# A change to a kernel

A Trainium2 kernel in raw Bass. Each change is traced through the code before it is run; then its result is given, and at the end why.

## The inputs

From the reference program:

~~~python
D_MODEL = 1024
BATCH = 1
SEQ = 256
DEPTH = 2
DEC_BATCH = 8
DEC_SEQ = 4
PAST_LEN = 1024
PAGE_SIZE = 128
N_EVEN = (DEPTH + 1) // 2
N_ODD = DEPTH // 2
HD_A = 64
D_A = D_MODEL // 2
H_A = D_A // HD_A
MOBA_BLOCK = 256
MOBA_TOPK = 3
Q_CHUNK = 16
N_BUCKETS = 32
MAX_DISTANCE = 128
C_CONV = D_MODEL // 2
CONV_W = 31
D_IN_EVEN = 3 * D_A + 2 * C_CONV
D_MIX_EVEN = D_A + C_CONV
D_GM = D_MODEL
GM_CHUNK = 128
G_C = 8
CG = D_GM // G_C
N_MEM = 256
H_X = 4
HD_X = D_MODEL // H_X
N_EXPERTS = 16
N_GROUPS = 4
EPG = N_EXPERTS // N_GROUPS
TOP_K = 2
D_FF = 512
ALPHA = (2 * DEPTH) ** 0.25
BETA = (8 * DEPTH) ** -0.25
LN_EPS = 1e-5
kernel_name = 'hybrid_moba_conv_gmlp_moe_decoder_step'
~~~

The reference program's inputs, by name, type and shape:

~~~text
x_prompt: float32 [1, 256, 1024]
x_sample: float32 [8, 4, 1024]
cache_k: float32 [1, 80, 128, 8, 64]
cache_v: float32 [1, 80, 128, 8, 64]
state_conv: float32 [1, 8, 30, 512]
cache_mem_k: float32 [2, 8, 256, 4, 256]
cache_mem_v: float32 [2, 8, 256, 4, 256]
page_table: int32 [8, 8]
mem_prompt: float32 [1, 256, 1024]
rel_bias: float32 [32, 8]
w_in_even: float32 [1, 1024, 2560]
conv_w: float32 [1, 31, 512]
conv_b: float32 [1, 512]
conv_ln_g: float32 [1, 512]
conv_ln_b: float32 [1, 512]
w_out_even: float32 [1, 1024, 1024]
w_in_odd: float32 [1, 1024, 2048]
sgu_ln_g: float32 [1, 1024]
sgu_ln_b: float32 [1, 1024]
sgu_w: float32 [1, 8, 128, 128]
sgu_b: float32 [1, 8, 128]
w_out_odd: float32 [1, 1024, 1024]
w_xq: float32 [2, 1024, 1024]
w_xkv: float32 [2, 1024, 2048]
w_xo: float32 [2, 1024, 1024]
w_router: float32 [1024, 16]
router_bias: float32 [16]
w_exp_gate: float32 [2, 16, 1024, 512]
w_exp_up: float32 [2, 16, 1024, 512]
w_exp_down: float32 [2, 16, 512, 1024]
ln_g: float32 [2, 3, 1024]
ln_b: float32 [2, 3, 1024]
~~~

## The kernel

This version passes the check below. Parts that the changes do not touch are left out, as marked.

~~~python
from contextlib import ExitStack
import numpy as np
import concourse.bass as bass
from concourse import mybir
ALU = mybir.AluOpType
ACT = mybir.ActivationFunctionType
X = mybir.AxisListType.X
F32 = mybir.dt.float32
I32 = mybir.dt.int32
BF16 = mybir.dt.bfloat16
P = 128
D = 1024
SEQ = 256
DB, DS = 8, 4
NTOK = SEQ + DB * DS
S0 = SEQ
DEPTH = 2
# ... lines 18 to 22 left out
NB_BUCKET, MAXDIST = 32, 128
NMEM, HX, HDX = 256, 4, 256
NE, NG, EPG, DFF = 16, 4, 4, 512
FT = D // P
ALPHA = (2 * DEPTH) ** 0.25
EPS = 1e-5
# ... lines 29 to 31 left out
KSTEPS, XSTEPS = 16, 8
PROMPT_SCORES_AFTER, PROMPT_VALUES_AFTER, MEMORY_VALUES_AFTER = 1, 10, 5
UNIT = 8 * 512
WARM, WARM_V = 32, 22
# ... lines 36 to 51 stand in the diff
    n = np.maximum(n, 0)
    half = NB_BUCKET // 2
    nf = np.maximum(n, 1).astype(np.float32)
    large = half + (np.log(nf / np.float32(half)) / np.float32(np.log(MAXDIST / half))
                    * np.float32(NB_BUCKET - half)).astype(np.int32)
    return np.where(n < half, n, np.minimum(large, NB_BUCKET - 1))
def shape_constants():
    c = np.zeros((P, NCONST), np.float32)
    c[:, C_ID:C_ID + P] = np.eye(P)
    row = np.arange(P)
    b4, q = row // 32, row % 4
    for g in range(2):
        for b in range(DB):
            for j in range(DS):
                seen = (b == 4 * g + b4) & (j <= q)
                c[:, C_OWN + 32 * g + 4 * b + j] = np.where(seen, 0.0, NEG)
    c[:, C_IDX:C_IDX + 4] = np.arange(1, 5)
    c[:, C_FIRST:C_FIRST + 4] = np.arange(4, 0, -1)
    e = np.arange(4)
    c[:, C_TRI:C_TRI + 16] = (e[None, :] < e[:, None]).astype(np.float32).reshape(-1)
    c[:, C_BEFORE:C_BEFORE + P] = row[:, None] < row[None, :]
    c[:, C_ONCE:C_ONCE + 48] = 1
    c[32:, C_ONCE + 32:C_ONCE + 48] = 0
    c[:, C_LIMIT:C_LIMIT + NFURTHER] = CAP * np.arange(1, NFURTHER + 1) + 0.5
    c[:, C_PLACE:C_PLACE + NE] = CAP * np.arange(NE)
    r = np.arange(32)
# ... lines 78 to 84 stand in the diff
        t[32 * j + bucket(n)[n >= 0], T_OH4 + np.arange(380)[n >= 0]] = 1
        k = np.arange(PAST)
        t[32 * j + bucket(PAST + j - k), T_OHS + k] = 1
        for b in range(DB):
            for i in range(j + 1):
                t[32 * j + bucket(np.array(j - i)), T_OHS + PAST + 4 * b + i] = 1
# ... lines 91 to 204 left out
def build(nc, x_prompt, x_sample, cache_k, cache_v, state_conv, cache_mem_k, cache_mem_v, page_table,
# ... lines 206 to 211 left out
    UIDX = {u: i for i, u in enumerate(units)}
    tiles = tile_order()
    TIDX = {(s, i): n for n, (s, i, _) in enumerate(tiles)}
# ... lines 215 to 221 left out
    with ExitStack() as ctx:
        def sb(name, shape, dt=F32):
            return ctx.enter_context(nc.sbuf_tensor(name, shape, dt))
        def sem(name):
            return ctx.enter_context(nc.semaphore(name))
# ... lines 227 to 234 left out
        cst = sb("cst", [P, NCONST])
# ... lines 236 to 244 left out
        acc = ctx.enter_context(nc.psum_tensor("acc", [P, NACC, 512], F32))
        psS = ctx.enter_context(nc.psum_tensor("psS", [P, 2, 512], F32))
        psN = ctx.enter_context(nc.psum_tensor("psN", [P, 512], F32))
        psV = ctx.enter_context(nc.psum_tensor("psV", [P, 512], F32))
# ... lines 249 to 258 left out
        ident = cst[:, C_ID:C_ID + P]
# ... lines 260 to 264 left out
        BIAS = view(4096, 8, 384)
# ... lines 266 to 278 left out
        PTP = view(16248, 2, 384)
# ... lines 280 to 295 left out
        PX = view(8192, 8, 256)
        XPT = view(10240, 2, 512)
# ... lines 298 to 301 left out
        YA = view(3072, 3, 1024)
        YB_OF = [view(8192, 3, 1024), view(12800, 3, 1024)]
# ... lines 304 to 311 left out
        WT = view(11766, 2, 3)
        IDX = arena[:, 11772:11778].bitcast(I32).rearrange("p (a b) -> p a b", b=3)
        LASTF = view(11778, 1)
# ... lines 315 to 318 left out
        LATEF, LATEI = view(11847, 1), arena[:, 11846:11847].bitcast(I32)
        STATS = view(11848, 3, 2, 6)
# ... lines 321 to 325 left out
        PAIR = view(12272, 6, CAP)
# ... lines 327 to 332 left out
        ABOVE = view(11264, NE - FIXED, NE - FIXED)
# ... lines 334 to 352 left out
        rows_of = [P, P, DB * DS]
        def dram(name, *shape):
            return nc.dram_tensor(name, shape, F32, kind="Internal").ap()
        by_slot = dram("by_slot", NROW, D)
# ... lines 357 to 419 left out
        down_used = sem("down_used")
        gathered = [sem(f"gathered{t}") for t in range(3)]
        gathered_first = [sem(f"gathered_first{t}") for t in range(3)]
# ... lines 423 to 427 left out
        late_ready = sem("late_weights_ready")
        late_turned = sem("late_weights_turned")
        late_read = sem("late_weights_read")
# ... lines 431 to 436 stand in the diff
        y_done = sem("y_done")
        class Chunks:
            def __init__(self, tag):
# ... lines 440 to 451 left out
                self.down = sem(f"{tag}_down")
# ... lines 453 to 455 left out
        def matrix_done(sp, j, n):
            sp.wait_ge((gate_up_used, gate_up_used, down_used)[j], n)
# ... lines 458 to 473 left out
        def full(eng, stage, i):
            eng.wait_ge(acc_full, FILLED[TIDX[stage, i] + 1])
# ... lines 476 to 484 left out
        def evacuated(eng, stage, i):
            eng.wait_ge(*emptied_by(TIDX[stage, i]))
# ... lines 487 to 489 left out
        def owned(who, stage, n):
            return [i for i in range(n) if OWNER[TIDX[stage, i]] == who]
# ... lines 492 to 514 left out
            return place(PLACE[u])
        GAMMA, BETA = (slot(UIDX["moe", DEPTH - 1, 3 * NE - 6])[:, 1024 * n:1024 * n + 1024] for n in range(2))
        free_a, free_b = slot(UIDX["moe", DEPTH - 1, 0]), slot(UIDX["moe", DEPTH - 1, 1])
        ROWS_A, ROWS_B = (s[:, 0:3072].rearrange("p (t d) -> p t d", t=3) for s in (free_a, free_b))
# ... lines 519 to 527 stand in the diff
        for n, k in enumerate(units):
            total[PLACE[n]] += 16 * (8 if k[0] in "KV" else 4 if k[0][:3] == "mem" else 1)
            LANDED.append(total[PLACE[n]])
        def arrived(eng, u, more=0):
# ... lines 532 to 538 left out
        def turn_of(nth):
            return 2 * (nth // 3) + nth % 3
        def xr(nth):
            return 8 * turn_of(nth)
# ... lines 543 to 559 left out
        def slot_free(sp, u):
            if BEFORE[u] is None or units[BEFORE[u]][:2] != units[u][:2]:
                if PLACE[u] == WIDE:
                    full(sp, f"xtok{units[u][1]}", 5)
                elif PLACE[u] == MIXQ:
                    sp.wait_ge(router_full, units[u][1] + 1)
                elif PLACE[u] >= SLOTS:
                    full(sp, *(("memT1", 3) if units[u][1] + 1 < DEPTH else ("mktok1", 3)))
                if PLACE[u] in (ARENA_B, ARENA_C):
                    sp.wait_ge(out_mem, 32 * (units[u][1] + 1))
# ... lines 570 to 574 left out
            elif k[0] in ("V", "memV"):
                sp.wait_ge(values_used, 4 * k[1] + k[2] + 1 if k[0] == "V" else 8 + 4 * k[1] + 2 * k[2] + k[3] + 1)
# ... lines 577 to 580 left out
        def _(sp):
            sp.dma_start(xtok[:, 0:2, :], x_prompt[0].rearrange("(t p) d -> p t d", p=P)).then_inc(in_x, 16)
            sp.dma_start(xtok[0:32, 2, :], x_sample.rearrange("b s d -> (b s) d")).then_inc(in_x, 16)
            sp.dma_start(pages[:, :], page_table.rearrange("(a b) n -> a (b n)", a=1)).then_inc(in_pages, 16)
            def mat(w, n):
                return w[:, 512 * n:512 * n + 512].rearrange("(k p) n -> p k n", p=P)
            def load(u, dst8):
                kind = units[u]
                s = unit_in[PLACE[u]]
                if kind[0] in "KV":
                    cache = cache_k if kind[0] == "K" else cache_v
                    _, g, c = kind
                    for b4 in range(4):
                        for t in range(2):
                            at = (4 * g + b4) * NPAGE + 2 * c + t
                            page = sp.value_load(pages[0:1, at:at + 1], min_val=0, max_val=NPHYS - 1)
                            sp.dma_start(dst8[:, 2 * b4 + t, :],
                                         cache[0, bass.ds(page, 1)].rearrange("a t h d -> (a t) (h d)")).then_inc(s, 16)
                    return
                if kind[0] == "memK":
                    _, l, g, h = kind
                    d4 = slot(u).rearrange("p (b t n) -> p b t n", b=4, t=2)
                    for b4 in range(4):
                        rows = cache_mem_k[l, 4 * g + b4].rearrange("(t p) h d -> p t (h d)", p=P)
                        sp.dma_start(d4[:, b4], rows[:, :, 512 * h:512 * h + 512]).then_inc(s, 16)
                    return
                if kind[0] == "memV":
                    _, l, g, t = kind
                    d4 = slot(u).rearrange("p (b n) -> p b n", b=4)
                    for b4 in range(4):
                        rows = cache_mem_v[l, 4 * g + b4].rearrange("(t p) h d -> p t (h d)", p=P)
                        sp.dma_start(d4[:, b4], rows[:, t, :]).then_inc(s, 16)
# ... lines 613 to 621 left out
                sp.dma_start(dst8, src).then_inc(s, 16)
            u = 0
            while u < len(units):
                if units[u] == ("K", 0, 0):
                    sp.wait_ge(in_pages, 16)
                if u == UIDX["V", 0, 0] + SLOTS:
                    sp.wait_ge(kt_read, KSTEPS)
                    sp.dma_start(memtok[0], mem_prompt[0].rearrange("(t p) d -> p t d", p=P)).then_inc(mem_in[0], 16)
                if units[u][0] != "moe":
                    slot_free(sp, u)
# ... lines 632 to 635 left out
                def experts_in(i, first, n):
                    for j in range(3 * n):
                        if first:
                            slot_free(sp, u + j)
                            e, at = j // 3, u + j
                        else:
                            at = u + 12 + j
                            if j % 3 == 0:
                                e = sp.value_load(ORDERI[0:1, bass.ds(FIXED + 3 * i + j // 3, 1)], min_val=FIXED, max_val=NE - 1)
                            matrix_done(sp, j % 3, NE * l + 2 + 3 * i + j // 3)
                        w = (w_exp_gate, w_exp_up, w_exp_down)[j % 3]
                        if j % 3 < 2:
                            sp.dma_start(slot(at), w[l, bass.ds(e, 1)].rearrange("a (p k) n -> p (a k n)", k=8))\
                              .then_inc(unit_in[PLACE[at]], 16)
                        else:
                            sp.dma_start(slot(at).rearrange("p (h n) -> p h n", h=2),
                                         w[l, bass.ds(e, 1)].rearrange("a (h p j) n -> p (a h) (j n)", h=2, j=2))\
                              .then_inc(unit_in[PLACE[at]], 16)
                experts_in(0, True, FIXED)
                sp.wait_ge(steps_ready, l + 1)
                with sp.Fori(0, (NE - 4) // 3) as i:
                    experts_in(i, False, 3)
# ... lines 658 to 663 stand in the diff
                sp.wait_ge(y_done, t + 1)
                sp.dma_start(y_prompt[0, P * t:P * t + P], ROWS_A[:, t, :]).then_inc(out_y, 16)
            sp.wait_ge(y_done, 3)
            sp.dma_start(y_sample.rearrange("b s d -> (b s) d"), ROWS_A[0:32, 2, :]).then_inc(out_y, 16)
            sp.wait_ge(out_y, 48)
        @block.tensor
        def _(pe):
            def mm(out, lhsT, rhs, first, last):
                return pe.matmul(out, lhsT, rhs, start=first, stop=last)
# ... lines 673 to 932 left out
            def token_sums(l):
                nth = 3 * l + 1
                pe.wait_ge(router_weights, l + 1)
                mm(SHIFT, ones_d[:, :], wrt_b[:, :], True, True)
                for t, r in enumerate(rows_of):
                    for k in range(8):
                        if t == 0:
                            if k < 6:
                                pe.wait_ge(centered, 3 * turn_of(nth) + k // 2 + 1)
# ... lines 942 to 948 left out
            def cross(l):
                nth = 3 * l + 1
# ... lines 951 to 1062 left out
            def turn_h(S, c):
                pe.wait_ge(S.h, c + 1)
                for j in range(2):
                    last = pe.transpose(psN[:, P * j:P * j + P], H.rearrange("p (c j) -> p j c", j=2)[:, j, :], ident)
                last.then_inc(S.turned, 1)
            def down(S, c, Wd):
                pe.wait_ge(S.y, c + 1)
                pe.wait_ge(S.ht, c + 1)
                for k in range(4):
                    for q in range(4):
                        last = mm(psV[32 * q:32 * q + 32, 0:256], HT[:, k % 2, 32 * (k // 2):32 * (k // 2) + 32],
                                  Wd[:, k, 256 * q:256 * q + 256], k == 0, k == 3)
                return last.then_inc(S.down, 1)
            def fetch(S, c, bank, later):
# ... lines 1077 to 1079 left out
                for t, r in enumerate(rows_of):
# ... lines 1081 to 1084 left out
            def turn_x(S, c, bank):
                pe.wait_ge(S.split, c + 1)
                for j in range(2):
                    last = pe.transpose(bank[:, P * j:P * j + P], XR[:, P * j:P * j + P], ident)
                last.then_inc(S.x_turned, 1)
            def mark(bank, signal):
                mm(bank[0:32, 511:512], ident[:, 0:32], ident[:, 0:1], True, True).then_inc(signal, 1)
            def late_weights_turned():
                pe.wait_ge(late_ready, KEEP)
# ... lines 1094 to 1104 stand in the diff
                    r = rows_of[t]
                    bank_free(pe, f"xtok{l}", i)
                    for f in range(4):
                        pe.wait_ge(x_ready, xr(3 * l + 1) + 4 * half + f + 1)
                        last = pe.transpose(ACC(f"xtok{l}", i)[0:r, P * f:P * f + P], xT[:, 4 * half + f, P * t:P * t + r], ident)
# ... lines 1110 to 1112 left out
                bank_free(pe, f"rank{l}", 0)
                R = ACC(f"rank{l}", 0)
                mm(R[:, 0:48], cst[:, C_BEFORE:C_BEFORE + P], MASK.rearrange("p t e -> p (t e)"), True, False)
# ... lines 1116 to 1128 left out
                def expert(e, n, i, last=None):
# ... lines 1130 to 1133 left out
                    else:
                        extra = pe.value_load(STEPI[0:1, bass.ds(2 * n, 1)], min_val=0, max_val=NFURTHER)
                        first = pe.value_load(STEPI[0:1, bass.ds(2 * n + 1, 1)], min_val=0, max_val=NCHUNK - 1)
                    turn_h(S, first)
                    expert_in(e, 2, i)
                    with pe.If(extra > 0):
                        with pe.Fori(0, extra) as j:
# ... lines 1141 to 1144 left out
                            down(S, c, Wd)
# ... lines 1146 to 1160 left out
                    else:
                        with pe.If(i < last):
                            on()
                        if l + 1 == DEPTH:
# ... lines 1165 to 1171 stand in the diff
                to_split, to_turn, to_mark = psS[:, 1, :], acc[:, spare_bank(l, 0), :], acc[:, spare_bank(l, 1), :]
                Wg, Wu, _ = matrices(0)
                fetch(S, 0, to_split, False)
                turn_x(S, 0, to_turn)
                expert_in(0, 0, 0), expert_in(0, 1, 0)
                gate_and_up(S, 0, Wg, Wu)
# ... lines 1178 to 1183 stand in the diff
                with pe.Fori(0, NE // 3) as i:
                    expert(1, 3 * i + 1, i)
                    expert(2, 3 * i + 2, i)
                    expert(3, 3 * i + 3, i, NE // 3 - 1)
                if l + 1 < DEPTH:
                    memory_keys(l + 1, (2, 3))
                    memory_values(l + 1, (0, 1))
                    for f in range(8):
                        bank_free(pe, f"xf{l}", f)
                        for t, r in enumerate(rows_of):
                            if f == 0:
                                pe.wait_ge(normed, 3 * l + t + 1)
# ... lines 1196 to 1212 stand in the diff
                        project("u", UIDX["in_odd", n], xT, 4 * n, lambda k: evacuated(pe, f"xf{l - 1}", k))
                    for n in range(2):
                        project("vv", UIDX["in_odd", 2 + n], xT, 4 * n)
                    mean_of("vmean", "vv", vT)
# ... lines 1217 to 1220 left out
                    for i in range(2):
                        bank_free(pe, "wm", i)
                        for g in range(4):
                            last = pe.transpose(ACC("wm", i)[:, P * g:P * g + P], WLD[:, 4 * i + g, :], ident)
# ... lines 1225 to 1227 left out
                    for g in range(8):
                        last = mm(ACC("wbd", 0)[0:32, 32 * g:32 * g + 32], W4R[:, g].rearrange("p b t -> p (b t)"),
                                  cst[0:DS, C_REP:C_REP + 32], True, True)
                    last.then_inc(acc_full, 1)
                    for i in range(6):
                        t, half = i // 2, i % 2
                        n = P if t < 2 else 32
                        bank_free(pe, "vtok", i)
                        for f in range(4):
                            if i < 2:
                                pe.wait_ge(vn_ready, 4 * half + f + 1)
                            last = pe.transpose(ACC("vtok", i)[0:n, P * f:P * f + P],
                                                vT[:, 4 * half + f, P * t:P * t + n], ident)
# ... lines 1241 to 1327 left out
        def sample_rows(eng, who, g):
# ... lines 1329 to 1331 left out
            for f in range(4):
                for r in range(2):
                    rr = slice(64 * r, 64 * r + 64)
                    h = 2 * f + r
                    ins = copy(mixT[rr, f, S0 + 16 * g:S0 + 16 * g + 16].rearrange("p (b q) -> p b q", b=4),
                               a[rr, f, :, 4 * h:4 * h + 4])
            ins.then_inc(emptied[who], 1)
        def ptpo(eng, who, table, l=None):
            copy = copier(eng, who)
            for s, i in table:
# ... lines 1342 to 1346 left out
                if s == "pt":
                    if i >= 2:
                        full(eng, "po", i // 2 - 1)
                    ins = copy(PTP[:, i % 2, :], a[:, 0:384])
                elif s == "po":
                    ins = copy(mixT[:, i, 0:SEQ], a[:, 0:SEQ])
                elif s == "xpt":
                    if i >= 2:
                        full(eng, f"xpo{l}", i - 2)
                    ins = copy(XPT[:, i % 2, :], a)
                else:
                    ins = copy(mixT[:, 2 * i:2 * i + 2, 0:SEQ], a.rearrange("p (f q) -> p f q", f=2))
                ins.then_inc(emptied[who], 1)
        @block.vector
        def _(dve):
            steps = [0]
            def link(ins):
                steps[0] += 1
                ins.then_inc(dve_step, 1)
                dve.wait_ge(dve_step, steps[0])
            taps = [(w, f, part) for w in range(CW) for f in range(3) for part in range(2)]
            def conv_taps(n):
                for _ in range(min(n, len(taps) - done[0])):
# ... lines 1370 to 1373 left out
                    if w:
                        dve.wait_ge(conv_step, done[0] - 5)
                        ins = dve.scalar_tensor_tensor(out=y, in0=u, scalar=tap, in1=y, op0=ALU.mult, op1=ALU.add)
                    else:
                        ins = dve.tensor_scalar(y, u, tap, cparT[:, f, 31:32], ALU.mult, ALU.add)
                    ins.then_inc(conv_step, 1)
# ... lines 1380 to 1424 left out
            for i in range(4):
                full(dve, "dbias", i)
                a = ACC("dbias", i).rearrange("p (m h) -> p h m", h=8)
                ins = dve.tensor_copy(BIAS[:, :, 128 + 64 * i:192 + 64 * i], a)
                if i >= 2:
                    ins = dve.tensor_copy(BIAS[:, :, 64 * i - 128:64 * i - 64], a)
                ins.then_inc(emptied["v"], 1)
# ... lines 1432 to 1444 left out
            def sample_softmax(g):
# ... lines 1446 to 1456 left out
                dve.tensor_scalar(nb, pen, sm, None, ALU.subtract).then_inc(negmax, 1)
# ... lines 1458 to 1480 left out
            dve.tensor_tensor(SALL[:, :, 128:384], SALL[:, :, 128:384],
                              st[:, 56:64].unsqueeze(2).to_broadcast([P, 8, 256]), ALU.mult).then_inc(probs, 1)
# ... lines 1483 to 1491 left out
            def center(stage, zz, n, done, step):
                full(dve, stage, 0)
                m = ACC(stage, 0)[:, 0:NTOK].unsqueeze(1).to_broadcast([P, step, NTOK])
                for c in range(0, n, step):
                    ins = dve.tensor_tensor(zz[:, c:c + step, :], zz[:, c:c + step, :], m, ALU.subtract)
                    ins.then_inc(done if c + step < n else emptied["v"], 1)
# ... lines 1498 to 1535 left out
            def router_operands(l):
                nth = 3 * l + 1
# ... lines 1538 to 1542 left out
            def router_scores(l):
# ... lines 1544 to 1547 left out
                dve.tensor_scalar(VE[0:32, 2:3], TOKEN_VAR[0:32, 2:3], EPS, None, ALU.add).then_inc(router_var, 1)
# ... lines 1549 to 1560 left out
            for l in range(DEPTH):
# ... lines 1562 to 1620 left out
                dve.tensor_tensor(PX, PX, st[:, 48:56].unsqueeze(2).to_broadcast([P, 8, 256]), ALU.mult).then_inc(probs, 1)
# ... lines 1622 to 1630 left out
                def mem_rows(g):
                    dve.wait_ge(values_used, 8 + 4 * l + 2 * g + 2)
                    dve.tensor_copy(XPV[:, 1, :], psN[:, :]).then_inc(xpv_ready, 1)
                    for half in range(2):
                        full(dve, f"xpvt{l}{g}", half)
                        a = ACC(f"xpvt{l}{g}", half).rearrange("p (f b c) -> p f b c", f=4, b=4)
                        for f in range(4):
                            h = 2 * half + f // 2
                            ins = dve.tensor_copy(mixT[:, 4 * half + f, S0 + 16 * g:S0 + 16 * g + 16].rearrange("p (b q) -> p b q", b=4),
                                                  a[:, f, :, 4 * h:4 * h + 4])
                        ins.then_inc(emptied["v"], 1)
# ... lines 1642 to 1686 left out
                link(dve.tensor_tensor(v3, v3, cst[:, C_FIRST:C_FIRST + 4].unsqueeze(1).to_broadcast([P, 3, 4]), ALU.mult))
                link(dve.tensor_reduce(mx, v3, X, ALU.max))
                link(dve.tensor_tensor(b3, v3, mx.unsqueeze(2).to_broadcast([P, 3, 4]), ALU.is_equal))
                link(dve.tensor_tensor(top.rearrange("p (g e) -> p g e", e=4), top.rearrange("p (g e) -> p g e", e=4),
                                       best.unsqueeze(2).to_broadcast([P, 12, 4]), ALU.mult))
                once = cst[:, C_ONCE:C_ONCE + 48].rearrange("p (t e) -> p t e", t=3)
                dve.tensor_tensor(MASK, top.rearrange("p (t e) -> p t e", t=3), once, ALU.mult).then_inc(comb_ready, 1)
                full(dve, f"rank{l}", 0)
                R = ACC(f"rank{l}", 0)
                S = chunks[l]
                seq = cst[:, C_SEQ:C_SEQ + CAP].unsqueeze(1).to_broadcast([P, 3, CAP])
                dve.tensor_tensor(PAIR[:, 0:3, :], R[:, 0:48].rearrange("p (t e) -> p t e", t=3)[:, :, 0:1].to_broadcast([P, 3, CAP]),
                                  seq, ALU.is_equal).then_inc(S.match, 1)
                dve.wait_ge(S.match, 1)
                dve.tensor_tensor(G, PAIR[:, 0:3, :], MASK[:, :, 0:1].to_broadcast([P, 3, CAP]), ALU.mult).then_inc(S.picked, 1)
                dve.wait_ge(totals_ready, l + 1)
                limits = cst[:, C_LIMIT:C_LIMIT + NFURTHER].unsqueeze(1).to_broadcast([P, NE, NFURTHER])
                link(dve.tensor_tensor(OVER, TOTALS.unsqueeze(2).to_broadcast([P, NE, NFURTHER]), limits, ALU.is_gt))
# ... lines 1705 to 1707 left out
                many = NE - FIXED
                link(dve.scalar_tensor_tensor(out=KEY, in0=MORE, scalar=float(CAP * NE), in1=cst[:, C_PLACE:C_PLACE + NE],
                                              op0=ALU.mult, op1=ALU.subtract))
                link(dve.tensor_tensor(ABOVE, KEY[:, FIXED:].unsqueeze(1).to_broadcast([P, many, many]),
                                       KEY[:, FIXED:].unsqueeze(2).to_broadcast([P, many, many]), ALU.is_gt))
                link(dve.tensor_reduce(HEAVIER, ABOVE, X, ALU.add))
                dve.tensor_copy(PLACED[:, 0:FIXED], cst[:, C_SEQ:C_SEQ + FIXED])
# ... lines 1715 to 1721 stand in the diff
                                       PLACED.unsqueeze(2).to_broadcast([P, NE, NE]), ALU.is_lt))
                link(dve.tensor_tensor(SQUARE, SQUARE, EACH.unsqueeze(1).to_broadcast([P, NE, NE]), ALU.mult))
                link(dve.tensor_reduce(BASE, SQUARE, X, ALU.add))
                dve.scalar_tensor_tensor(out=POS, in0=BASE.unsqueeze(1).to_broadcast([P, 3, NE]), scalar=float(CAP),
                                         in1=R[:, 0:48].rearrange("p (t e) -> p t e", t=3), op0=ALU.mult, op1=ALU.add)\
                    .then_inc(emptied["v"], 1)
                evacuated(dve, f"rank{l}", 0)
# ... lines 1729 to 1731 left out
                dve.tensor_scalar(SLOTNO, cst[:, C_SEQ:C_SEQ + CAP], float(CAP), None, ALU.add).then_inc(S.seq, 1)
                link(dve.tensor_tensor(ROW[:, 1, :], ROW[:, 1, :], ROW[:, 0, :], ALU.subtract))
                def pick(c):
                    dve.wait_ge(S.seq, c)
                    dve.tensor_tensor(PAIR, ROW.rearrange("p a t -> p (a t)").unsqueeze(2).to_broadcast([P, 6, CAP]),
                                      SLOTNO.unsqueeze(1).to_broadcast([P, 6, CAP]), ALU.is_equal).then_inc(S.match, 1)
                    dve.wait_ge(S.match, c + 1)
                    dve.wait_ge(S.fetched, c)
                    dve.tensor_tensor(G, PAIR[:, 0:3, :], PAIR[:, 3:6, :], ALU.add).then_inc(S.picked, 1)
                    dve.tensor_scalar(SLOTNO, SLOTNO, float(CAP), None, ALU.add).then_inc(S.seq, 1)
                def hidden(c):
                    dve.wait_ge(S.silu, c + 1)
                    dve.tensor_tensor(H[64:128, :], SG[64:128, :], psS[64:128, 0, 0:256], ALU.mult).then_inc(S.h, 1)
                def hidden_turned(c):
                    dve.wait_ge(S.turned, c + 1)
                    dve.tensor_copy(HT, psN[:, 0:256].rearrange("p (j m) -> p j m", j=2)[:, :, 64:128]).then_inc(S.ht, 1)
                def rows_out(c):
                    dve.wait_ge(S.down, c + 1)
# ... lines 1750 to 1767 left out
                dve.tensor_copy(LASTI, LASTF).then_inc(steps_ready, 1)
                dve.tensor_copy(IDX, ROW).then_inc(slots_ready, 1)
                dve.wait_ge(steps_ready, l + 1)
                last = dve.value_load(LASTI[0:1, 0:1], min_val=NE - 1, max_val=NCHUNK - 1)
                if l + 1 == DEPTH:
                    late = dve.value_load(LATEI[0:1, 0:1], min_val=NE - 1 - KEEP, max_val=NCHUNK - 1 - KEEP)
# ... lines 1774 to 1780 left out
                link(dve.tensor_tensor(COMB, tmp.rearrange("p (t e) -> p t e", t=3),
                                       mx.unsqueeze(2).to_broadcast([P, 3, NE]), ALU.mult))
                for nth in range(2):
                    link(dve.tensor_tensor(PICK, POS, ROW[:, nth, :].unsqueeze(2).to_broadcast([P, 3, NE]), ALU.is_equal))
                    link(dve.scalar_tensor_tensor(out=PICK, in0=PICK, scalar=1.0 / ALPHA, in1=COMB,
                                                  op0=ALU.mult, op1=ALU.mult))
                    link(dve.tensor_reduce(WT[:, nth, :], PICK, X, ALU.add))
                hidden_turned(1)
                with dve.Fori(1, last if l + 1 < DEPTH else late) as c:
                    pick(c + 3)
                    hidden(c + 1)
                    dve.wait_ge(S.stored, 16 * c)
                    rows_out(c)
                    hidden_turned(c + 1)
# ... lines 1795 to 1797 left out
                YA_L, YB = (YA, YB_OF[l]) if l + 1 < DEPTH else (ROWS_A, ROWS_B)
                def x_and_first(t):
                    r = rows_of[t]
                    dve.wait_ge(gathered_first[t], 16 * (l + 1))
                    y = YB[0:r, t, :].rearrange("p (m k) -> p m k", k=8)
                    link(dve.scalar_tensor_tensor(out=y, in0=y, scalar=WT[0:r, 1, t:t + 1],
                                                  in1=XSPLIT[0:r, t].rearrange("p k m -> p m k"), op0=ALU.mult, op1=ALU.add))
# ... lines 1805 to 1811 stand in the diff
                    else:
                        ins.then_inc(summed, 1)
                def z_stats(t, source):
                    r = rows_of[t]
                    for half in range(2):
                        ins = dve.bn_stats(STATS[0:r, t, half, :], source[half])
                    link(ins)
                    link(dve.bn_aggr(MV[0:r, t, :], STATS[0:r, t].rearrange("p a b -> p (a b)")))
                    dve.tensor_scalar(VE[0:r, t:t + 1], MV[0:r, t, 1:2], EPS / ALPHA ** 2, None, ALU.add).then_inc(var_ready, 1)
                def z_scale(t):
                    r = rows_of[t]
                    dve.wait_ge(sd_ready, 3 * l + t + 1)
                    link(dve.reciprocal(RS[0:r, t:t + 1], SD[0:r, t:t + 1]))
                    dve.scalar_tensor_tensor(out=NM[0:r, t:t + 1], in0=MV[0:r, t, 0:1], scalar=-1.0, in1=RS[0:r, t:t + 1],
                                             op0=ALU.mult, op1=ALU.mult).then_inc(norm_ready, 1)
                def y_rows(t, middle, away):
                    r = rows_of[t]
# ... lines 1829 to 1855 stand in the diff
                        ins = dve.tensor_copy(KEPT[CAP * c:CAP * c + CAP, 256 * q:256 * q + 256], psV[32 * q:32 * q + 32, 0:256])
                    ins.then_inc(signal, 1)
                if l + 1 < DEPTH:
                    for t in range(3):
                        x_and_first(t)
                    for t, r in enumerate(rows_of):
                        x_and_both(t)
                        z_stats(t, [YA[0:r, t, 512 * h:512 * h + 512] for h in range(2)])
# ... lines 1864 to 1868 left out
                else:
                    pick(late + 3)
                    hidden(late + 1)
# ... lines 1872 to 1894 stand in the diff
        @block.scalar
        def _(act):
            cm = common(act, "s")
            act.dma_start(cst[:, :], const).then_inc(in_const, 16)
# ... lines 1899 to 1906 left out
            for i in range(2):
                full(act, "sbias", i)
                act.activation(SBIAS[:, 512 * i:512 * i + 512], ACC("sbias", i), ACT.Copy).then_inc(emptied["s"], 1)
# ... lines 1910 to 1914 left out
            def prompt_exp(h):
                for t in range(2):
                    r = slice(0, 128) if t == 0 else slice(128, 384)
# ... lines 1918 to 1932 left out
            def weighted_values(g):
                act.wait_ge(smp_out, g + 1)
                act.activation(PV, psV[:, :], ACT.Copy).then_inc(smp_read, 1)
# ... lines 1936 to 1953 left out
            def root(signal, stage):
                evacuated(act, stage, 0)
                act.activation(std[:, :], rs[:, :], ACT.Sqrt).then_inc(signal, 1)
# ... lines 1957 to 1980 left out
            def squares(nth):
                for c in range(4):
                    if c < 3:
                        act.wait_ge(centered, 3 * turn_of(nth) + c + 1)
# ... lines 1985 to 1987 left out
            def finish(nth, tiles=range(8)):
                for f in tiles:
                    act.wait_ge(scaled, 8 * turn_of(nth) + f + 1)
                    act.activation(xT[:, f, :], zT[:, f, :], ACT.Identity, bias=parT[:, f, 6 + nth:7 + nth]).then_inc(x_ready, 1)
# ... lines 1992 to 1996 left out
            for l in range(DEPTH):
# ... lines 1998 to 2022 left out
                for h in range(4):
                    act.wait_ge(negmax, nm + h + 1)
                    for t in range(2):
                        ins = act.activation(PX[:, 2 * h + t, :], ACC(f"xs{l}", h)[:, 256 * t:256 * t + 256], ACT.Exp,
                                             bias=st[:, 16 + 2 * h + t:17 + 2 * h + t],
                                             accum_out=st[:, 32 + 2 * h + t:33 + 2 * h + t])
                    ins.then_inc(emptied["s"], 1)
# ... lines 2030 to 2035 left out
                def mem_rows(g):
                    act.wait_ge(values_used, 8 + 4 * l + 2 * g + 2)
                    act.activation(XPV[:, 0, :], psV[:, :], ACT.Copy).then_inc(xpv_ready, 1)
# ... lines 2039 to 2063 left out
                def split(c):
                    act.wait_ge(S.fetched, c + 1)
                    act.activation(XR, psS[:, 1, 0:256], ACT.Copy).then_inc(S.split, 1)
# ... lines 2067 to 2071 left out
                def silu(c):
                    act.wait_ge(S.gate_up, c + 1)
                    act.activation(SG[64:128, :], psS[0:64, 0, 0:256], ACT.Silu).then_inc(S.silu, 1)
# ... lines 2075 to 2086 left out
                if l + 1 < DEPTH:
                    act.wait_ge(out_mem, 32 * (l + 1))
                    memory_keys(l + 1, (0, 1, 2, 3))
                    for t, r in enumerate(rows_of):
# ... lines 2091 to 2095 left out
                            norm_rows(l, t - 1)
                    norm_rows(l, 2)
                    memory_values(l + 1, (1,))
                    evac(act, "s", f"xf{l}", 8, lambda f, a: act.activation(
# ... lines 2100 to 2116 stand in the diff
                        act.wait_ge(act_step, 3 * t - 2)
                        act.activation(middle, total, ACT.Copy, scale=-1.0 / D).then_inc(act_step, 1)
                        act.wait_ge(act_step, 3 * t - 1)
                        act.activation(used, z, ACT.Square, bias=middle, accum_out=power).then_inc(act_step, 1)
                        act.wait_ge(act_step, 3 * t)
                        act.activation(SD[0:r, t:t + 1], power, ACT.Sqrt, bias=EPS_Z[0:r], scale=1.0 / D).then_inc(sd_ready, 1)
        @block.gpsimd
        def _(pool):
# ... lines 2125 to 2129 left out
            for i, w in enumerate((conv_b, conv_ln_g, conv_ln_b)):
# ... lines 2131 to 2173 left out
            for l in range(DEPTH):
# ... lines 2175 to 2177 left out
                if l == 0:
# ... lines 2179 to 2182 left out
                    for n in range(NXT):
                        r = min(P, NROW - P * n)
                        pool.dma_start(by_slot[P * n:P * n + r], NOUGHT[0:r]).then_inc(slots_zero, 16)
# ... lines 2186 to 2198 left out
                else:
                    late = pool.value_load(LATEI[0:1, 0:1], min_val=NE - 1 - KEEP, max_val=NCHUNK - 1 - KEEP)
                with pool.Fori(0, last + 1 if l + 1 < DEPTH else late + 1) as c:
                    pool.wait_ge(S.y, c + 2)
                    pool.dma_start(by_slot[slot_rows(c)], YS).then_inc(S.stored, 16)
                if l + 1 < DEPTH:
                    pool.wait_ge(S.stored, 16 * last)
                else:
                    pool.wait_ge(gate_up_used, NE * l + 1)
                    pool.wait_ge(S.stored, 16 * late + 16)
                pool.tensor_tensor(SPARE, LASTF[0:1], LASTF[0:1], ALU.add).then_inc(all_stored, 1)
                pool.wait_ge(all_stored, 2 * l + 1)
# ... lines 2211 to 2229 stand in the diff
                    pool.dma_start(BSG, sgu_b.rearrange("a g t -> a (g t)").to_broadcast([P, D])
                                   .rearrange("p (g t) -> p g t", g=8)).then_inc(g_in, 16)
                    pool.dma_start(W4, sgu_w[0, :, 0:4, 0:4].rearrange("g t s -> t g s")).then_inc(g_in, 16)
# ... lines 2233 to 2235 left out
                    pool.tensor_copy(W4R, W4.unsqueeze(2).to_broadcast([DS, 8, DB, DS])).then_inc(w_masked, 1)
# ... lines 2237 to 2263 left out
~~~

## The check

Each version is built for the chip and then run in the instruction-level simulator with its race detector on. The run must end, and the outputs must be finite and agree with the reference within bounds. A version can fail by a data race, a semaphore race, a deadlock, NaN or inf, wrong values, a read of memory that it has not written, or a refusal by the build. The simulator fills memory that was never written with NaN and refuses most reads of bytes that still belong to an earlier tile.

## Change 1, to the kernel above

~~~diff
--- before.py
+++ after.py
@@ -36,16 +36,16 @@
 NACC = 4
 C_ID, C_OWN, C_IDX, C_FIRST, C_TRI = 0, 128, 192, 196, 200
 C_BEFORE, C_ONCE, C_LIMIT, C_PLACE, C_BLOCK, C_REP, C_SEQ, C_DEAL = 216, 344, 392, 400, 416, 448, 480, 512
-NCONST = 524
+NCONST = 536
 CAP = 32
-KEEP = 3
+KEEP = 4
 HELD = KEEP * CAP
 NCHUNK = NE + (2 * NTOK - NE) // CAP
 NROW = CAP * NCHUNK
 NXT = -(-NROW // P)
 NFURTHER = -(-NTOK // CAP) - 1
 FIXED = 4
-DEAL = (7, 2, 5, 1, 4, 0, 6, 3, 11, 10, 8, 9)
+DEAL = ((7, 2, 5, 1, 4, 0, 6, 3, 11, 10, 8, 9), (8, 2, 5, 1, 4, 0, 6, 3, 11, 10, 7, 9))
 T_OH4, T_OHS = 0, 380
 NTABLE = 380 + PAST + DB * DS
 def bucket(n):
@@ -78,7 +78,7 @@
     c[:32, C_BLOCK:C_BLOCK + 32] = (r[:, None] // 4 == r[None, :] // 4) & (r[:, None] <= r[None, :])
     c[:4, C_REP:C_REP + 32] = np.tile(np.eye(4), 8)
     c[:, C_SEQ:C_SEQ + CAP] = np.arange(CAP)
-    c[:, C_DEAL:C_DEAL + NE - FIXED] = FIXED + np.array(DEAL)
+    c[:, C_DEAL:C_DEAL + DEPTH * (NE - FIXED)] = FIXED + np.array(DEAL).reshape(-1)
     t = np.zeros((P, NTABLE), np.float32)
     for j in range(4):
         n = np.arange(380) - 252 + 128 - j
@@ -431,6 +431,7 @@
         summed = sem("gathered_rows_summed")
         kept = {"v": sem("last_rows_kept_by_dve"), "s": sem("last_rows_kept_by_act")}
         z_ready = sem("z_ready")
+        z_opened = sem("z_banks_opened")
         act_step = sem("act_step")
         out_y = sem("out_y")
         all_stored = sem("all_stored")
@@ -519,9 +520,10 @@
         KEPT = free_a[:, 3072:4096]
         LATE = free_b[:, 3648:3648 + 3 * HELD].rearrange("p (t m) -> p t m", t=3)
         LATE_T = free_b[0:HELD, 3072:3072 + NTOK]
-        after = TIDX[f"rank{DEPTH - 1}", 0] + 1
-        Z = [[acc[:, (after + b) % NACC, :] for b in banks] for banks in ((2, 3), (0, 1))] + [[psS[:, h, :] for h in range(2)]]
-        LATE_PSUM = acc[0:HELD, after % NACC, 0:NTOK]
+        Z = [acc[:, 2:4, :], psS[:, :, :], acc[:, 0:2, :]]
+        Z_ROWS = [z.rearrange("p h d -> p (h d)") for z in Z]
+        LATE_PSUM = acc[0:HELD, 1, 0:NTOK]
+        fill_w, fill_x = cst[0:CAP, 0:64].bitcast(BF16), cst[0:CAP, 0:256].bitcast(BF16)
         GONE, FLOOR, EPS_Z = PICK.rearrange("p t e -> p (t e)")[:, 0:6 * KEEP].rearrange("p (c a) -> p c a", a=6), KEY[:, 0:1], KEY[:, 1:2]
         LANDED = []
         total = [0] * (SLOTS + EXTRA)
@@ -658,6 +660,7 @@
                 u += 3 * NE
                 if l + 1 == DEPTH:
                     sp.wait_ge(gate_up_used, NE * l + NE - 1)
+                    sp.wait_ge(gathered[2], 16 * (l + 1))
                     sp.dma_start(GAMMA, ln_g[l, 2:3].to_broadcast([P, D])).then_inc(ln_rows, 16)
                     sp.dma_start(BETA, ln_b[l, 2:3].to_broadcast([P, D])).then_inc(ln_rows, 16)
             for t in range(2):
@@ -1094,11 +1097,11 @@
                 for t, r in enumerate(rows_of):
                     last = pe.transpose(LATE_PSUM[:, P * t:P * t + r], LATE[0:r, t, :], ident[0:r, 0:r])
                 last.then_inc(late_turned, 1)
-            def first_z(t, halves):
+            def open_z(t):
                 r = rows_of[t]
-                pe.wait_ge(summed, t + 1)
-                for half in halves:
-                    mm(Z[t][half][0:r], ident[0:r, 0:r], ROWS_A[0:r, t, 512 * half:512 * half + 512], True, False)
+                for half in range(2):
+                    last = mm(Z[t][0:r, half, :], fill_w[:, 0:r], fill_x, True, True)
+                last.then_inc(z_opened, 1)
             def experts(l):
                 for i in range(6):
                     t, half = i // 2, i % 2
@@ -1165,7 +1168,6 @@
                             with pe.Else():
                                 pe.wait_ge(S.rows, c + 2)
                                 late_weights_turned()
-                                first_z(0, (0, 1))
                         pe.wait_ge(S.rows, c + 2)
                     down(S, c, Wd)
                     mark(to_mark, down_used)
@@ -1178,6 +1180,8 @@
                 fetch(S, 1, to_split, True)
                 turn_x(S, 1, to_turn)
                 evacuated(pe, f"rank{l}", 0)
+                if l + 1 == DEPTH:
+                    open_z(0)
                 pe.wait_ge(first_ready, l + 1)
                 expert(0, 0, 0)
                 pe.wait_ge(steps_ready, l + 1)
@@ -1196,17 +1200,16 @@
                             last = pe.transpose(ACC(f"xf{l}", f)[:, P * t:P * t + r], YA[0:r, t, P * f:P * f + P], ident[0:r, 0:r])
                         last.then_inc(acc_full, 1)
                 else:
+                    open_z(1)
                     pe.wait_ge(late_read, 1)
+                    open_z(2)
                     for t, r in enumerate(rows_of):
-                        if t < 2:
-                            first_z(t + 1, (0,))
+                        pe.wait_ge(summed, t + 1)
                         pe.wait_ge(kept["v"], 1)
                         pe.wait_ge(kept["s"], 1)
                         for half in range(2):
-                            last = mm(Z[t][half][0:r], LATE_T[:, P * t:P * t + r], KEPT[0:HELD, 512 * half:512 * half + 512], False, True)
+                            last = mm(Z[t][0:r, half, :], LATE_T[:, P * t:P * t + r], KEPT[0:HELD, 512 * half:512 * half + 512], False, True)
                         last.then_inc(z_ready, 1)
-                        if t < 2:
-                            first_z(t + 1, (1,))
             for l in range(DEPTH):
                 if l:
                     for n in range(2):
@@ -1715,7 +1718,7 @@
                 link(dve.tensor_tensor(ABOVE, HEAVIER.unsqueeze(2).to_broadcast([P, many, many]),
                                        cst[:, C_SEQ:C_SEQ + many].unsqueeze(1).to_broadcast([P, many, many]), ALU.is_equal))
                 dve.tensor_scalar(EACH, MORE, 1.0, None, ALU.add)
-                link(dve.tensor_tensor(ABOVE, ABOVE, cst[:, C_DEAL:C_DEAL + many].unsqueeze(1).to_broadcast([P, many, many]),
+                link(dve.tensor_tensor(ABOVE, ABOVE, cst[:, C_DEAL + many * l:C_DEAL + many * l + many].unsqueeze(1).to_broadcast([P, many, many]),
                                        ALU.mult))
                 link(dve.tensor_reduce(PLACED[:, FIXED:], ABOVE, X, ALU.add))
                 link(dve.tensor_tensor(SQUARE, PLACED.unsqueeze(1).to_broadcast([P, NE, NE]),
@@ -1805,7 +1808,10 @@
                 def x_and_both(t):
                     r = rows_of[t]
                     dve.wait_ge(gathered[t], 16 * (l + 1))
-                    ins = dve.scalar_tensor_tensor(out=YA_L[0:r, t, :], in0=YA_L[0:r, t, :], scalar=WT[0:r, 0, t:t + 1],
+                    if l + 1 == DEPTH:
+                        dve.wait_ge(z_opened, t + 1)
+                    ins = dve.scalar_tensor_tensor(out=YA_L[0:r, t, :] if l + 1 < DEPTH else Z_ROWS[t][0:r],
+                                                   in0=YA_L[0:r, t, :], scalar=WT[0:r, 0, t:t + 1],
                                                    in1=YB[0:r, t, :], op0=ALU.mult, op1=ALU.add)
                     if l + 1 < DEPTH:
                         link(ins)
@@ -1829,27 +1835,27 @@
                     dve.wait_ge(sd_ready, 3 * l + t + 1)
                     link(dve.reciprocal(RS[0:r, t:t + 1], SD[0:r, t:t + 1]))
                     dve.wait_ge(ln_rows, 32)
-                    for half in range(2):
-                        h = slice(512 * half, 512 * half + 512)
-                        ins = dve.scalar_tensor_tensor(out=ROWS_A[0:r, t, h], in0=Z[t][half][0:r], scalar=middle,
-                                                       in1=GAMMA[0:r, h], op0=away, op1=ALU.mult)
-                    link(ins)
+                    link(dve.scalar_tensor_tensor(out=ROWS_A[0:r, t, :], in0=Z_ROWS[t][0:r], scalar=middle,
+                                                  in1=GAMMA[0:r, :], op0=away, op1=ALU.mult))
                     dve.scalar_tensor_tensor(out=ROWS_A[0:r, t, :], in0=ROWS_A[0:r, t, :], scalar=RS[0:r, t:t + 1],
                                              in1=BETA[0:r, :], op0=ALU.mult, op1=ALU.add).then_inc(y_done, 1)
-                def late_weights():
+                def late_weights(chunks_kept):
                     seq = cst[:, C_SEQ:C_SEQ + CAP].unsqueeze(1).to_broadcast([P, 6, CAP])
                     row6, wt6 = ROW.rearrange("p a t -> p (a t)"), WT.rearrange("p a t -> p (a t)")
-                    dve.memset(EPS_Z, EPS / ALPHA ** 2)
-                    link(dve.tensor_scalar(FLOOR, LASTF, float(CAP), float(CAP - HELD), ALU.mult, ALU.add))
-                    for c in range(KEEP):
-                        ins = dve.tensor_scalar(GONE[:, c, :], row6, FLOOR, float(-CAP * c), ALU.subtract, ALU.add)
-                    link(ins)
-                    for c in range(KEEP):
+                    if chunks_kept[0] == 0:
+                        dve.memset(EPS_Z, EPS / ALPHA ** 2)
+                        link(dve.tensor_scalar(FLOOR, LASTF, float(CAP), float(CAP - HELD), ALU.mult, ALU.add))
+                        for c in range(KEEP):
+                            ins = dve.tensor_scalar(GONE[:, c, :], row6, FLOOR, float(-CAP * c), ALU.subtract, ALU.add)
+                        link(ins)
+                    for c in chunks_kept:
                         link(dve.tensor_tensor(PAIR, GONE[:, c, :].unsqueeze(2).to_broadcast([P, 6, CAP]), seq, ALU.is_equal))
                         link(dve.tensor_tensor(PAIR, PAIR, wt6.unsqueeze(2).to_broadcast([P, 6, CAP]), ALU.mult))
-                        dve.tensor_tensor(LATE[:, :, CAP * c:CAP * c + CAP], PAIR[:, 0:3, :], PAIR[:, 3:6, :], ALU.add)                            .then_inc(late_ready, 1)
+                        dve.tensor_tensor(LATE[:, :, CAP * c:CAP * c + CAP], PAIR[:, 0:3, :], PAIR[:, 3:6, :], ALU.add)\
+                            .then_inc(late_ready, 1)
                         dve.wait_ge(late_ready, c + 1)
-                    link(dve.scalar_tensor_tensor(out=wt6, in0=GONE[:, 0, :], scalar=0.0, in1=wt6, op0=ALU.is_lt, op1=ALU.mult))
+                    if chunks_kept[-1] == KEEP - 1:
+                        link(dve.scalar_tensor_tensor(out=wt6, in0=GONE[:, 0, :], scalar=0.0, in1=wt6, op0=ALU.is_lt, op1=ALU.mult))
                 def rows_kept(c, n, signal):
                     dve.wait_ge(S.down, late + 2 + c)
                     for q in range(n):
@@ -1872,23 +1878,27 @@
                     dve.wait_ge(S.stored, 16 * late)
                     rows_out(late)
                     hidden_turned(late + 1)
-                    late_weights()
+                    late_weights((0, 1))
                     pick(late + 4)
                     hidden(late + 2)
                     rows_kept(0, 4, S.y)
                     hidden_turned(late + 2)
-                    x_and_first(0)
-                    x_and_both(0)
-                    x_and_first(2)
+                    late_weights((2, 3))
+                    pick(late + 5)
                     hidden(late + 3)
                     rows_kept(1, 4, S.y)
                     hidden_turned(late + 3)
+                    x_and_first(0)
                     x_and_first(1)
+                    hidden(late + 4)
+                    x_and_both(0)
+                    hidden_turned(late + 4)
+                    x_and_first(2)
+                    rows_kept(3, 1, kept["v"])
                     x_and_both(1)
-                    rows_kept(2, 2, kept["v"])
                     x_and_both(2)
                     dve.wait_ge(z_ready, 1)
-                    z_stats(0, Z[0])
+                    z_stats(0, [Z[0][:, h, :] for h in range(2)])
                     y_rows(0, MV[:, 0, 0:1], ALU.subtract)
                     y_rows(1, MV[:, 1, 0:1], ALU.add)
                     y_rows(2, MV[0:32, 2, 0:1], ALU.add)
@@ -2100,17 +2110,21 @@
                         xT[:, f, :], a[:, 0:NTOK], ACT.Identity, bias=parT[:, f, 3 * l + 8:3 * l + 9],
                         scale=parT[:, f, 3 * l + 2:3 * l + 3]))
                 else:
+                    def rows_kept(c, quarters, signal):
+                        act.wait_ge(S.down, last + 1 - (KEEP - 1 - c))
+                        for q in quarters:
+                            ins = act.activation(KEPT[CAP * c:CAP * c + CAP, 256 * q:256 * q + 256], psV[32 * q:32 * q + 32, 0:256],
+                                                 ACT.Copy)
+                        ins.then_inc(signal, 1)
+                    rows_kept(2, (0, 1, 2, 3), S.y)
                     act.wait_ge(late_turned, 1)
                     act.activation(LATE_T, LATE_PSUM, ACT.Copy).then_inc(late_read, 1)
-                    act.wait_ge(S.down, last + 1)
-                    for q in (2, 3):
-                        ins = act.activation(KEPT[HELD - CAP:HELD, 256 * q:256 * q + 256], psV[32 * q:32 * q + 32, 0:256], ACT.Copy)
-                    ins.then_inc(kept["s"], 1)
+                    rows_kept(3, (1, 2, 3), kept["s"])
                     act.wait_ge(var_ready, 3 * l + 1)
                     act.activation(SD[:, 0:1], VE[:, 0:1], ACT.Sqrt).then_inc(sd_ready, 1)
                     for t in (1, 2):
                         r = rows_of[t]
-                        z, used = (acc[:, after % NACC:after % NACC + 2, :] if t == 1 else psS)[0:r], ROWS_B[0:r, t, :].rearrange("p (h d) -> p h d", h=2)
+                        z, used = Z[t][0:r], ROWS_B[0:r, t, :].rearrange("p (h d) -> p h d", h=2)
                         total, middle, power = (STATS[0:r, t, 0, 0:1], MV[0:r, t, 0:1], STATS[0:r, t, 0, 1:2])
                         act.wait_ge(z_ready, t + 1)
                         act.activation(used, z, ACT.Identity, accum_out=total).then_inc(act_step, 1)
@@ -2211,19 +2225,20 @@
                 pool.wait_ge(out_mem, 32 * (l + 1))
                 pool.wait_ge(slots_ready, l + 1)
                 YA_L, YB_L = (YA, YB_OF[l]) if l + 1 < DEPTH else (ROWS_A, ROWS_B)
-                for t, r in enumerate(rows_of):
-                    pool.indirect_dma_start(YB_L[0:r, t, :], None, by_slot,
-                                            bass.IndirectOffsetOnAxis(IDX[0:r, 1, t:t + 1], 0)).then_inc(gathered_first[t], 16)
-                    if l + 1 == DEPTH:
-                        pool.indirect_dma_start(YA_L[0:r, t, :], None, by_slot,
-                                                bass.IndirectOffsetOnAxis(IDX[0:r, 0, t:t + 1], 0)).then_inc(gathered[t], 16)
+                def gather(nth, t):
+                    r = rows_of[t]
+                    pool.indirect_dma_start((YA_L, YB_L)[nth][0:r, t, :], None, by_slot,
+                                            bass.IndirectOffsetOnAxis(IDX[0:r, nth, t:t + 1], 0))\
+                        .then_inc((gathered, gathered_first)[nth][t], 16)
+                if l + 1 < DEPTH:
+                    gather(1, 0), gather(1, 1), gather(1, 2)
+                else:
+                    gather(1, 0), gather(1, 1), gather(0, 0), gather(1, 2), gather(0, 1), gather(0, 2)
                 if l + 1 < DEPTH:
                     pool.wait_ge(S.stored, 16 * last + 16)
                     pool.tensor_tensor(SPARE, LASTF[0:1], LASTF[0:1], ALU.add).then_inc(all_stored, 1)
                     pool.wait_ge(all_stored, 2 * l + 2)
-                    for t, r in enumerate(rows_of):
-                        pool.indirect_dma_start(YA[0:r, t, :], None, by_slot,
-                                                bass.IndirectOffsetOnAxis(IDX[0:r, 0, t:t + 1], 0)).then_inc(gathered[t], 16)
+                    gather(0, 0), gather(0, 1), gather(0, 2)
                 if l == 0:
                     pool.wait_ge(var_ready, 3)
                     pool.dma_start(WLD, sgu_w[0].rearrange("g t s -> t g s")).then_inc(g_in, 16)
~~~

### Trace

1. Hunks in order.
- Constants: `NCONST` 536, `KEEP` 4 (so `HELD` 128), `DEAL` two rows, `C_DEAL` table of 24.
- New semaphore `z_opened`.
- `Z` becomes three bank pairs: acc 2:4, psS, acc 0:2. `LATE_PSUM` goes to acc bank 1. `fill_w` and `fill_x` are bf16 views of `cst`.
- SP waits `gathered[2]` before loading GAMMA and BETA.
- PE: `first_z` goes, `open_z` comes. `open_z(0)` precedes the experts; (1) and (2) follow them.
- DVE: deal columns by layer; `x_and_both` writes PSUM; `y_rows` takes one wide instruction; `late_weights` is split in two; the tail is reordered.
- ACT: keeps chunk 2 whole and three quarters of chunk 3.
- Pool: gathers reordered.

2. Sizes. C_DEAL 512 + 2*12 = 536, equal to `NCONST`. The second deal row, 8,2,5,1,4,0,6,3,11,10,7,9, is a permutation of 0..11. For l=1 the slice is 524:536. `LATE` ends at 3648+384 = 4032, below 4096. `LATE_T` is 128 partitions, columns 3072:3360, clear of LATE. `KEPT` needs 128 partitions and has them. `GONE` takes 24 of PICK's 48 columns. All fit.

3. Chunk arithmetic. Last = 15 gives late = 11 by the `value_load` bounds. The DVE loop picks up to late+2; the tail picks late+3, +4, +5 = last+1, as the old tail did with late+4 = last+1. `hidden` runs late+1..late+4 = last, and `hidden_turned` likewise. Does `pick(late+5)` wait too early? It needs S.fetched 16 before hidden(14). The loop's pattern is pick(c+3) before hidden(c+1), the same distance. It closes.

4. `S.y` now comes from two engines. rows_out(11) brings it to 13, rows_kept(0) to 14, rows_kept(1) to 15; ACT's `rows_kept(2, ..., S.y)` waits S.down >= last = 15 and brings it to 16. down(14) issues only after S.y >= 15, so ACT's increment is ordered after DVE's. down(15) waits S.y >= 16, so psV is not overwritten before ACT has read it. DVE's row formula for chunk 2 would be late+4 = 15, the same value.

5. Chunk 3: DVE takes quarter 0, ACT quarters 1, 2, 3. Both read the psV bank, but in different 32-partition quadrants, which the Trainium skill's PSUM page calls clean. KEPT partitions 96:128 get disjoint columns. PE waits both `kept`. The earlier KEPT rows reach PE through S.y before down(15).

6. `late_weights((0, 1))`, then `((2, 3))`. Is PAIR shared wrongly with pick? pick reads PAIR into G, and the next writer is on the same engine, behind `hidden_turned`'s wait on S.turned or the next pick's wait on S.seq. LATE's read of PAIR is followed by `dve.wait_ge(late_ready, c + 1)`. Counts run 1..4 and PE waits `KEEP` = 4. FLOOR = 32*15 + 32 - 128 = 416 = 32*13?

7. Correction by count: 480 - 96 = 384 = 32*12, which is late+1. Right. WT is masked only at the end of (2, 3), and x_and_first(0) now stands after that. Both halves precede hidden(14), and PE asks for late_ready only in the last expert's Else, so no cycle arises.

8. The opening matmul. `fill_w` is 32 by 128 bf16, `fill_x` 32 by 512 bf16, out r by 512 fp32 in one bank: legal. Every operand column lies in the loaded `cst`. fp32 1.0 yields bf16 halves 0 and 1. NEG's value is left out, so its low half is not known. With start=True, the written bits of all 512 columns are set.

9. Then DVE writes Z and the last matmul has start False. The PSUM page says VectorE writes leave the bits alone and a matmul without first_mm adds where they are set. So z = DVE sum + late part. DVE waits `z_opened` t+1; PE waits `summed` t+1 before adding. The output is fp32, the inputs are SBUF: legal.

10. Does anything clear the bits of Z[0] between open_z(0) and the last matmul? In that span PE runs every expert, with `turn_x` in `to_turn` and `mark(to_mark, ...)` at column 511, start True. If either spare bank were acc 2 or 3, bits of quadrant 0 would be cleared and values overwritten. `spare_bank` and `tile_order` are left out. The old code wrote Z[0] at after+2 and after+3 and then still ran `mark(to_mark, down_used)`, so to_mark is after or after+1. With after % 4 = 0 that avoids banks 2 and 3, and rank's bank is 3, which fits `open_z(0)` standing directly behind `evacuated(pe, "rank...")`. after = 1 with to_mark = 2 would break it. The printed lines do not decide this.

11. LATE_PSUM in bank 1: if to_mark is bank 1, the final mark could run while ACT reads LATE_PSUM, since down(15) is not ordered after `late_read`. Columns 0:288 and 511 are disjoint bytes, but bank and quadrant would be shared. This too hangs on `spare_bank`; it stays open.

12. open_z(1) writes psS after down(15), which waited S.ht for chunk 15; that followed hidden(15), hence silu and DVE's read of psS half 0. Half 1's last split comes before the S.rows count (c + 2) that PE waits for ahead of down(15). Free. open_z(2) covers bank 1 and comes after `pe.wait_ge(late_read, 1)`.

13. Deadlock. x_and_first(0) and (1) stand before hidden(15) and need gathers; Pool waits S.stored 16*late+16, fed by rows_out(11), already issued. x_and_both(0) needs `gathered[0]`, third in Pool's queue, and z_opened 1, set before the experts. x_and_both(1) needs open_z(1), after down(15), whose HT came from hidden_turned(late+4) earlier on DVE. x_and_both(2) needs late_read: ACT waits down 15 and late_turned, both free of DVE's later work. SP's wait on gathered[2] blocks the GAMMA and BETA loads, needed in y_rows later, and the output stores behind them, which wait for y_done anyway.

14. Gathers write the first 3072 columns of free_a and free_b, apart from KEPT and LATE. For l = 0, `gather(1, ·)` then `gather(0, ·)` reproduces the former order and semaphores. In ACT, `Z[t][0:r]` is [r, 2, 512], matching `used`; t=1 is psS and t=2 is acc 0:2, as the opening has them.

15. Weighing: counts, written bits, handover of S.y and waits all close. The riskiest access is DVE's write to `Z_ROWS[t]` followed by the accumulate, closed by z_opened and `summed`. The remaining doubt is the spare banks against acc 2:4 and bank 1, on unseen lines; it would show as a race or wrong values. The forecast is a pass.

Verdict before the run: it passes the check (chance of passing: 68 in 100).

### Result

The version failed with a data race.

~~~text
PsumBankConflict: PSUM bank conflict (core 0): PE WRITE(acc) and the earlier Activation READ(acc) both use PSUM bank 1, partitions 0-31, and nothing orders them: the earlier instruction is Activation instruction #474 and engine PE is only synchronized with Activation instructions through #473.
Prior Instruction I-10200 : ACT Activation wait:S[late_weights_turned]>=1 out=[dt.float32@ring_set+23552:[[24576, 128], [1, 288]]] in=[dt.float32@acc_set+512:[[2048, 128], [1, 288]], 0, 1, 0] func=ActivationFunctionType.Copy  update:S[late_weights_read]++1
Current Instruction I-7636 :  PE Matmult out=[dt.float32@acc_set+1023:[[2048, 32], [1, 1]]] in=[dt.float32@cst_set:[[536, 128], [1, 1]], dt.float32@cst_set:[[536, 128], [1, 32]]] start_tensor_calc=True stop_tensor_calc=True tile_size=(128, 32) tile_position=(0, 0)  update:S[down_used]++1
~~~

## Trying a fix

Step 11 found it. PE's I-7636, writing `acc` element 1023 and raising `down_used`, is the final `mark(to_mark, down_used)`; Activation's #474, I-10200, reads `LATE_PSUM` at 512. Both use bank 1. Restoring its likely former bank 0 separates them; `late_read` still guards `open_z(2)`.

~~~diff
--- before.py
+++ after.py
@@ -523,5 +523,5 @@
         Z = [acc[:, 2:4, :], psS[:, :, :], acc[:, 0:2, :]]
         Z_ROWS = [z.rearrange("p h d -> p (h d)") for z in Z]
-        LATE_PSUM = acc[0:HELD, 1, 0:NTOK]
+        LATE_PSUM = acc[0:HELD, 0, 0:NTOK]
         fill_w, fill_x = cst[0:CAP, 0:64].bitcast(BF16), cst[0:CAP, 0:256].bitcast(BF16)
         GONE, FLOOR, EPS_Z = PICK.rearrange("p t e -> p (t e)")[:, 0:6 * KEEP].rearrange("p (c a) -> p c a", a=6), KEY[:, 0:1], KEY[:, 1:2]
~~~

The mark stays in bank 1 while ACT reads bank 0, and `open_z(2)` takes both only after `late_read`. The 288 columns still fit one bank. The risk is `to_turn`, likely bank 0: its last reader must be done before the late transposes, as the old `after` placement likely already required. The later accumulation into DVE-written banks could still hide a second fault, but its waits close, so a pass is likely. Chance of passing: 87 in 100.

The patched version stopped with an error in the simulator.

~~~text
RuntimeError: I-7647: start=False matmul into acc outside an open accumulation group in that PSUM bank (none started, already stopped, or the data belongs to another group): missing start=True?
~~~

### A second try, on top of the first

The first fault is gone: no bank conflict is reported, and the accumulation fault it hid now shows. I-7647 is a matmul with start=False into `acc`. After the experts the only such lines printed are the `LATE_T` by `KEPT` products; t=0 comes first, in `Z[0]`, `acc` banks 2 and 3. Their openings are the `fill_w` matmuls of `open_z`, called with `True, True`: start and stop in one, so each group is already stopped when the late product arrives. The removed `first_z` passed `True, False`. Step 9 weighed the written bits alone. The opening must leave its group open, and the late product's `False, True` must close it. The line serves all three `Z` pairs, so changing it mends the same slip in `psS` and `acc` 0:2.

~~~diff
--- before.py
+++ after.py
@@ -1101,5 +1101,5 @@
                 r = rows_of[t]
                 for half in range(2):
-                    last = mm(Z[t][0:r, half, :], fill_w[:, 0:r], fill_x, True, True)
+                    last = mm(Z[t][0:r, half, :], fill_w[:, 0:r], fill_x, True, False)
                 last.then_inc(z_opened, 1)
             def experts(l):
~~~

Opening and late product name the same partitions and 512 columns, so the group stays open until `False, True` closes it. The marks use bank 1 before `open_z(2)`, and `to_turn` is likely bank 0, so neither disturbs `Z[0]` in banks 2 and 3. The risk is the DVE write inside an open group: the simulator may refuse it or treat the data as foreign. The written bits themselves support the addition, so a pass is likelier than not. Chance of passing: 77 in 100.

The patched version passed the check.

The runs confirm that the bank change removes the race and that DVE may write into the open group; the patched version was not run on a chip. The bank change cures the race without an added wait. On trn2 the stop flag has no observable effect, so the second edit only quiets the simulator's group rule and changes nothing on a chip. "must close it" is untested. That `to_turn` is "likely bank 0" rests on left-out lines.

## Why change 1 failed

Two engines' accesses to one PSUM bank and 32-partition quadrant must be ordered, even at disjoint columns. The rule comes from the message and from the Trainium skill's PSUM page. On a chip an overlap in time raises PSUM_COLLISION and can give the read wrong data. Before the change, `acc[0:HELD, after % NACC, 0:NTOK]` kept LATE_PSUM out of the mark's bank.

The second rule is the simulator's: as the message puts it, a matmul with start False such as this late product needs an accumulation group in that bank that has been started and not stopped. `first_z` met it with `True, False`. On a chip the bits that `open_z` sets last with either stop flag.

The trace in hindsight. Step 11 described the exact pair, "the final mark could run while ACT reads LATE_PSUM", and left it open. Step 15 then forecast a pass with that doubt standing.

The printed code was enough. In the passing kernel the mark ran after `first_z(0, (0, 1))` had opened banks after+2 and after+3, and beside ACT's read of bank `after`. So `to_mark` had to be after+1. ACT's slice `after % NACC:after % NACC + 2` rules out 3. With `after % NACC` 0 the mark is in bank 1 and meets LATE_PSUM; with 1 or 2 it is in bank 2 or 3, where the final mark overwrites column 511 of Z[0] and clears that bank's written bits in partitions 0-31. Each case fails.

Step 10 stopped at "after or after+1". The printed lines leave the value of `after % NACC` open, as it said, but they show a failure for each value. Its suspicion of a mark inside Z[0] is ruled out by the mark's bank in the message. Steps 8 and 9 reasoned rightly about the written bits but passed over the stop flag, although the diff shows `first_z` leaving its group open. Step 6's 416 was corrected properly in step 7 to 384.

To carry over. When a PSUM buffer moves to another bank, work out which matmuls can write that bank, small marker matmuls included, and require that each be ordered with every other engine's access to the same bank and quadrant, even at disjoint columns. When the matmul that opens a sum is replaced, compare its start and stop flags with the old one's too.
